# A change to a kernel

A Trainium2 kernel in raw Bass. Each change is traced through the code before it is run; then its result is given, and at the end why.

## The inputs

From the reference program:

~~~python
D_MODEL = 1024
BATCH = 1
SEQ = 256
DEPTH = 1
N_META = 16
D_MIX = D_MODEL
D_HYENA = D_MIX // 2
D_HGRN = D_MIX - D_HYENA
HYENA_ORDER = 2
SHORT_CONV = 3
FILTER_EMB = 33
FILTER_BANDS = (FILTER_EMB - 1) // 2
FILTER_HIDDEN = 64
DECAY_TARGET = 1e-2
FAST_DECAY_PCT = 0.3
SLOW_DECAY_PCT = 1.5
HGRN_HEAD_DIM = 128
HGRN_HEADS = D_HGRN // HGRN_HEAD_DIM
CHUNK = 64
N_GROUPS = 8
EXPERTS_PER_GROUP = 8
N_EXPERTS = N_GROUPS * EXPERTS_PER_GROUP
TOP_K = 2
D_EXPERT = D_MODEL // 2
MOE_BLOCK = 128
D_HYENA_PROJ = (HYENA_ORDER + 1) * D_HYENA
D_HGRN_PROJ = 5 * D_HGRN
D_IN_PROJ = D_HYENA_PROJ + D_HGRN_PROJ
EPS = 1e-6
DEPTH_2 = 2
N_MEM = 256
N_BRANCH = 5
BRANCH_WIDTH = D_MODEL // 2
N_HEADS = 4
HEAD_DIM = BRANCH_WIDTH // N_HEADS
SB_BLOCK = 128
GMLP_BLOCK = 128
GM_GROUPS = 4
CONV_WIDTH = 4
ROPE_BASE = 10000.0
_first_inputs = second_inputs
_narrow_inputs = second_inputs
_drawn_inputs = setup_inputs
def setup_inputs(seed=0):
    out = dict(first_inputs(seed))
    for name, value in second_inputs(seed + 1).items():
        if name != "x":
            out[name + "_2"] = value
    return out
def setup_inputs(seed=0):
    import zlib
    import numpy as np
    out = dict(_drawn_inputs(seed))
    spreads = {}
    factors = {'lb_bwd': 4.615,
     'b_fgate_2': 26.088,
     'hgrn_norm': 3.975,
     'filt_freq': 3.375,
     'hyena_norm': 2.772,
     'norm_ffn': 3.011}
    for name, (base, spread) in spreads.items():
        noise = np.random.default_rng([zlib.crc32(name.encode()), seed]).standard_normal(out[name].shape)
        drawn = base * np.exp(spread * noise) if base else spread * noise
        out[name] = jnp.asarray(drawn.astype(out[name].dtype))
    for name, factor in factors.items():
        out[name] = (out[name] * factor).astype(out[name].dtype)
    return out
~~~

## The kernel

This version passes the check below. Parts that the changes do not touch are left out, as marked.

~~~python
import math
from contextlib import ExitStack
import numpy as np
import concourse.bass as bass
from concourse import mybir
F32 = mybir.dt.float32
I32 = mybir.dt.int32
ALU = mybir.AluOpType
ACT = mybir.ActivationFunctionType
AX = mybir.AxisListType.X
P = 128
D = 1024
# ... lines 13 to 47 left out
WSLOT = 4096
# ... lines 49 to 51 left out
RING = 6
# ... lines 53 to 67 left out
ON_TOKENS = ("sb_v", "ml_v", "rt_v", "gm_v")
# ... lines 69 to 73 left out
U_BANK = (1, 4, 5)
# ... lines 75 to 77 left out
        self.parts, self.at, self.n = [], {}, 0
# ... lines 79 to 82 left out
        self.at[name] = (self.n, a.shape[1])
# ... lines 84 to 123 left out
    for at, kt, qs in ((0, 0, np.arange(SEQ)), (SEQ, 1, np.arange(P, SEQ))):
# ... lines 125 to 197 left out
        self.eng, self.sem, self.base, self.n = eng, sem, 0, 0
# ... lines 199 to 209 left out
    def __init__(self, arena, at=0):
        self.arena, self.at = arena, at
# ... lines 212 to 220 left out
def norm_squares(act, src, squares, done):
    act.activation(squares, src, ACT.Square).then_inc(done, 1)
# ... lines 223 to 229 left out
def build_program(nc, d, spot):
    with ExitStack() as ctx:
        named = {}
        def sem(name):
            if name not in named:
                named[name] = nc.alloc_semaphore(name)
            return named[name]
        ring = ctx.enter_context(nc.sbuf_tensor("ring", [P, RING, WSLOT], F32))
        arena = ctx.enter_context(nc.sbuf_tensor("arena", [P, SHARED_W], F32))
        early = ctx.enter_context(nc.sbuf_tensor("early", [P, WSLOT], F32))
# ... lines 240 to 269 left out
        scratch = ring[:, RING - 2:RING, :].rearrange("p a b -> p (a b)")
# ... lines 271 to 274 left out
        assert m2.at <= 2 * WSLOT
# ... lines 276 to 325 left out
        ly.at = kept_at
        rt_q, rt_k = ly.take(4, SEQ), ly.take(4, SEQ)
        rt_qk = arena[:, kept_at:kept_at + 8 * SEQ]
        ly.at = kept_at + 2 * KD * SEQ
# ... lines 330 to 339 left out
        kept.at = kv_at
# ... lines 341 to 354 left out
        spare = ring[:, RING2:RING, :].rearrange("p a b -> p (a b)")
# ... lines 356 to 380 left out
        assert lw.at <= (RING - RING2) * WSLOT
# ... lines 382 to 386 left out
        lw = Layout(spare, 2 * WSLOT)
        post_sq = lw.take(KD, SEQ)
        merged = lw.take(2, D)
        assert lw.at <= (RING - RING2) * WSLOT
# ... lines 391 to 423 left out
        def unit_slot(u):
            key = unit_key[u]
            return ring[:, SLOT2[key], :] if key < RING2 else ring[:, key, :] if key < RING - 1 else early[:, :]
# ... lines 427 to 430 left out
        def gate_blocks(plan, b):
            lo, hi = (unit_slot(plan.merge_unit + 3 * b + i).rearrange("p (k n) -> p k n", n=D) for i in range(2))
            return lo[:, :, 0:HALF], lo[:, :, HALF:D], hi[:, :, 0:HALF], hi[:, :, HALF:D]
# ... lines 434 to 783 left out
        def layers_act(act):
# ... lines 785 to 787 left out
            for plan in plans:
# ... lines 789 to 791 left out
                def take(name, i, dst, scale=None):
                    j = job(name, i)
                    job_done(act, j)
                    src = ps[:, j % 2, :] if name in ON_TOKENS else ps[:, j % 2, 0:SEQ]
                    if name == "sb_v":
                        scale = pre_col[:, i:i + 1]
                    ins = act.copy(dst, src) if scale is None else act.mul(dst, src, scale)
# ... lines 799 to 991 left out
        def layers_dve(dve):
            vc = Chain(dve, sem("dve_layer_chain"))
            link, tick = vc.link, vc.tick
            for plan in plans:
# ... lines 996 to 1167 left out
                def head_scale(src, tag, y, done):
                    w(f"{tag}_r", 1, 1)
                    link(dve.tensor_tensor(xr(src), xr(src), xr(hn_r), ALU.mult))
                    dve.tensor_tensor(xr(y), xr(y), xr(src), ALU.mult).then_inc(sem(done), 1)
# ... lines 1172 to 1236 left out
                def gather(b, i, out, g, u):
                    w("gate_r", Q, 4 * b + i + 1)
                    if i == 2:
                        w("up_prod", G, 7 * b + 6)
                        src, tile = ps[:, U_BANK[0], :], g
                    else:
                        w("up_q", U, 3 * b + (1, 2, 0, 3)[i])
                        src, tile = u, u
                    if b == 0:
                        dve.tensor_tensor(out, src, g, ALU.mult).then_inc(sem("merged"), 1)
# ... lines 1247 to 1250 left out
                    ins = dve.tensor_tensor(tile, src, g, ALU.mult)
# ... lines 1252 to 1339 left out
        m5 = Layout(ring[:, RING - 3, :])
# ... lines 1341 to 1345 left out
        assert m5.at <= WSLOT
        head_sq, hyena_sq = (spectra[:, i, 0:2, :].rearrange("p a b -> p (a b)").rearrange("p (a b) -> p a b", b=SEQ) for i in range(2))
        def strip_of(n):
            return 4 * UNIT_ORDER[n // 4] + n % 4
        def late_evacuated(eng, n):
            eng.wait_ge(sem("late_out"), n - WOVEN + 1 if n < WOVEN + 4 else 4 + 2 * (n - WOVEN - 3))
        e1 = Layout(arena, free_at)
        xn = e1.take(2, D)
        e1.take(2, NG + NE)
        pick = e1.take(2, NE)
        slot_of = e1.take(2, NE)
        chosen = e1.take(2, NE)
        small = e1.take(24, 16)
        onehot = e1.take(2, P)
        weighted = e1.take(2, P)
        xg = e1.take(KD, P)
        back = e1.take(SEQ)
        gate_e = e1.take(FE)
        mid = e1.take(FE)
        mid_t = e1.take(FE // P, P)
        y_slot = e1.take(D)
        spot_at = free_at + EXPERT_W - FE * 3 - D
        spot_w = arena[:, spot_at:spot_at + WSLOT]
        assert spot_at + WSLOT <= kept_at + 6 * SEQ
        router = Layout(arena, free_at).take(KD, NG + NE)
        assert free_at + KD * (NG + NE) <= forward_end
        tok_col = rstd[:, SEQ:SEQ + 2]
        assert e1.at == free_at + EXPERT_W, e1.at - free_at
        mem_w = [arena[:, at:at + WSLOT] for at in (kept_end, SHARED_W - WSLOT)]
        assert kept_end + WSLOT <= spectra_end - 4 * HALF
        mem_first = spectra[:, 2, :, :].rearrange("p a b -> p (a b)").rearrange("p (a b) -> p a b", b=SEQ)
        mem_sq = [spectra[:, i, 2:4, :].rearrange("p a b -> p (a b)").rearrange("p (a b) -> p a b", b=SEQ) for i in range(2)]
        out_sq = xr(conv[:, 4:HY, :])[:, 0:KD * SEQ].rearrange("p (a b) -> p a b", b=SEQ)
        x_tok = h[:, :, META:T]
        an = a[:, :, 0:SEQ]
        block_one = ExitStack()
        block = block_one.enter_context(nc.Block())
        m6 = Layout(ring[:, RING - 3, :])
        gained = m6.take(KD, T)
        ones_early = m6.take(P)
        eps_early = m6.take(1)
        sum_sq = m6.take(T)
        def job_evacuated(eng, j):
            eng.wait_ge(sem(f"strip_out{j % 2}"), j // 2 + 1)
        def strip_at(j):
            return ps[:, j % 2, 0:T]
        def spectrum_bank(o, i):
            return 2 + (5 * o + i) % 6
        @block.sync
        def _(sp):
            sp.dma_start(xr(h[:, 0:4, :]), d["h"][:, 0:4 * T]).then_inc(sem("in_h0"), 16)
            sp.dma_start(param1, d["param1"]).then_inc(sem("in_param1"), 16)
            first = ring[:, SLOT1[0], :].rearrange("p (s n) -> p s n", s=4)
            for i in range(4):
                sp.dma_start(first[:, i, :], d["w_first"][UNIT_ORDER[0]][:, i * KD * P:(i + 1) * KD * P]).then_inc(sem(f"w1_raw{i}"), 16)
                if i == 0:
                    sp.dma_start(xr(h[:, 4:KD, :]), d["h"][:, 4 * T:KD * T]).then_inc(sem("in_h1"), 16)
                    sp.dma_start(feat[0:33, 0:TZ], d["features"][0:33, 0:TZ]).then_inc(sem("in_feat"), 16)
                    sp.dma_start(fw1[0:33, :], d["filt_w1"]).then_inc(sem("in_feat"), 16)
                    sp.dma_start(fw2[0:64, :], d["filt_w2"]).then_inc(sem("in_feat"), 16)
            for u, unit in enumerate(UNIT_ORDER):
                if u == 0:
                    sp.dma_start(fw3[0:64, :, :], d["filt_w3"].rearrange("k (a b) -> k a b", b=HALF)).then_inc(sem("in_w3"), 16)
                    sp.dma_start(xr(window), d["features"][:, TZ:TZ + 3 * HALF]).then_inc(sem("in_w3"), 16)
                    continue
                if u >= 3:
                    sp.wait_ge(sem("strip"), 4 * (u - 2))
                sp.dma_start(ring[:, SLOT1[u % 3], :], d["w_first"][unit]).then_inc(sem(f"w1_in{u % 3}"), 16)
                if u == 2:
                    sp.dma_start(early[:, :], d["w_experts"][5][:, WSLOT:2 * WSLOT]).then_inc(sem("early_in"), 16)
                if u == 1:
                    sp.dma_start(const, d["const"]).then_inc(sem("in_const"), 16)
                    sp.dma_start(pos_i[:, :], d["positions"].partition_broadcast(P)).then_inc(sem("in_pos"), 16)
                    for l in range(LAYERS):
                        sp.dma_start(param2[:, l * w_param2:(l + 1) * w_param2], d["param2"][l]).then_inc(sem("in_param2"), 16)
                    sp.dma_start(four, d["fourier"]).then_inc(sem("in_four"), 16)
            def expert_pair(v, g, free):
                s = (v + 2) % RING
                sp.wait_ge(sem("unit_free"), free + v + 2)
                src = d["w_experts"][bass.ds(g * 6 + v // 2, 1), :, :].rearrange("a p n -> (a p) n")
                sp.dma_start(ring[:, s:s + 2, :].rearrange("p a n -> p (a n)"), src).then_inc(sem(f"w2_in{s}"), 16)
# ... lines 1427 to 1434 stand in the diff
                s = FIRST_SLOT[v]
                sp.dma_start(ring[:, s, :], unit_rows(v)).then_inc(sem(f"w2_in{s}"), 16)
            sp.wait_ge(sem("z"), 12)
            first_unit(2)
            sp.wait_ge(sem("strip"), STRIPS)
            first_unit(0)
            sp.wait_ge(sem("gate"), NH)
            first_unit(4)
            sp.wait_ge(sem("scan_ps"), 2 * NH)
            first_unit(1)
            sp.wait_ge(sem("mixed_hy"), 4)
            sp.wait_ge(sem("mixed_hg"), NH)
            sp.wait_ge(sem("rstd_mem"), 1)
            sp.dma_start(mem_w[0], d["w_mem"][0]).then_inc(sem("in_mem_w"), 16)
            sp.wait_ge(sem("strip"), STRIPS + 4)
            first_unit(5)
            sp.wait_ge(sem("strip"), STRIPS + KD)
            first_unit(6)
            sp.wait_ge(sem("ss_ffn"), 1)
            sp.dma_start(spot_w, unit_rows(3)).then_inc(sem("spot_in"), 16)
            sp.wait_ge(sem("mem_t0"), KD)
            sp.wait_ge(sem("mem_t1"), KD)
            sp.dma_start(mem_w[1], d["w_mem"][1]).then_inc(sem("in_mem_w"), 16)
            for v, used in ((7, 0), (8, 1), (9, 2), (10, 4)):
                sp.wait_ge(sem("unit_free"), 6 + used + 1)
                first_unit(v)
            for g in range(1, NH + 2):
                for v in range(0, 10, 2):
                    expert_pair(v, g, g * 12 + (g == 1 and v < 4))
                for v in (10, 11):
                    expert_last(v, g, g * 12)
                if g == NH - 1:
                    sp.wait_ge(sem("mem_ps"), NH)
                    sp.dma_start(mem_w[0], d["w_mem"][2]).then_inc(sem("in_mem_w"), 16)
                if g == NH + 1:
                    sp.wait_ge(sem("mem_ps"), NH + 2)
                    sp.dma_start(mem_w[1], d["w_mem"][3]).then_inc(sem("in_mem_w"), 16)
            sp.wait_ge(sem("rounds"), 1)
            n_rounds = sp.value_load(rounds[0:1, 0:1], min_val=1, max_val=SEQ // CAP)
            with sp.Fori(NH + 2, n_rounds * NGRP) as it:
                g = sp.snap(it % NGRP)
                for v in range(0, 10, 2):
                    expert_pair(v, g, it * 12)
                for v in (10, 11):
                    expert_last(v, g, it * 12)
            for u in range(RING2):
                sp.wait_ge(sem("unit_free"), n_rounds * (NGRP * 12) + (SLOT2[u] - 2) % RING + 1)
                layer_unit(sp, u)
        @block.tensor
        def _(pe):
            def weights(n):
                if n < RAW:
                    pe.wait_ge(sem(f"w1_raw{n}"), 16)
                elif n % 4 == 0:
                    pe.wait_ge(sem(f"w1_in{n // 4 % 3}"), 16 * (n // 12 + (n // 4 % 3 > 0)))
                return ring[:, SLOT1[n // 4 % 3], :].rearrange("p (s k m) -> p s k m", s=4, k=KD)[:, n % 4]
            def strip(n):
                w = weights(n)
                if n < WOVEN:
                    if n >= 2:
                        job_evacuated(pe, n - 2)
                    out = strip_at(n)
                else:
                    if n > WOVEN:
                        late_evacuated(pe, n - 1)
                    out = ps[:, 3, 0:T]
                for k in range(KD):
                    if n == 0:
                        pe.wait_ge(sem("gained_mix"), k + 1)
                    last = pe.matmul(out, w[:, k, :], (gained if n < RAW else a)[:, k, :], start=(k == 0), stop=(k == KD - 1))
                last.then_inc(sem("strip"), 1)
            strip(0)
            pe.wait_ge(sem("in_feat"), 48)
            pe.matmul(ps[0:64, 2, 0:TZ], fw1[0:33, :], zT[0:33, :], start=True, stop=True).then_inc(sem("hid"), 1)
            pe.wait_ge(sem("sq_mix"), 1)
            pe.matmul(ps[:, 3, 0:T], ones_early, sum_sq, start=True, stop=True).then_inc(sem("ss_mix"), 1)
            strip(1)
            strip(2)
            pe.wait_ge(sem("hid_act"), 1)
            pe.matmul(ps[0:64, 2, 0:TZ], fw2[0:64, :], hid[0:64, :], start=True, stop=True).then_inc(sem("hid"), 1)
# ... lines 1515 to 1662 left out
                    for k in range(KD):
                        last = pe.matmul(ps[:, 7, 0:SEQ], ones, mem_sq[k // 4][:, k % 4, :], start=(k == 0), stop=(k == KD - 1))
                    last.then_inc(sem("ss_mem"), 1)
                pe.wait_ge(sem("scores"), it + 1)
                pe.wait_ge(sem("state"), it + 1)
                if hd >= 1 and not bwd:
                    pe.wait_ge(sem("head"), hd)
                for c in range(NCH):
                    last = pe.matmul(ps[:, out, c * CHH:(c + 1) * CHH], vt[c][0:CHH, hd * P:(hd + 1) * P],
                                     sc_m[0:CHH, b, c * CHH:(c + 1) * CHH], start=(c == 0 and not bwd), stop=False, skip_group_check=True)
                    if c != (NCH - 1 if bwd else 0):
                        i = c if bwd else c - 1
                        last = pe.matmul(ps[:, out, c * CHH:(c + 1) * CHH], states[:, b, i * P:(i + 1) * P],
                                         f_q[:, b, c * CHH:(c + 1) * CHH], start=False, stop=False, skip_group_check=True)
                last.then_inc(sem("scan_ps"), 1)
                if it == 5:
                    pe.wait_ge(sem("z"), 10)
                    head_sum(0)
                    head_sum(1)
            w_out = [weights(STRIPS + n) for n in range(KD)]
            pe.wait_ge(sem("mixed_hy"), 4)
            pe.wait_ge(sem("mixed_hg"), NH - 1)
            for n in range(4):
                for k in range(KD - 1):
                    pe.matmul(ps[:, 4 + n // 2, n % 2 * SEQ:(n % 2 + 1) * SEQ], w_out[n][:, k, :], mixed(k),
                              start=(k == 0 and n % 2 == 0), stop=False, skip_group_check=True)
                if n == 0:
                    head_sum(NH - 1)
            pe.wait_ge(sem("mixed_hg"), NH)
            pe.sem_inc(sem("unit_free"), 4)
            for n in range(4):
                pe.matmul(ps[:, 4 + n // 2, n % 2 * SEQ:(n % 2 + 1) * SEQ], w_out[n][:, KD - 1, :], mixed(KD - 1),
                          start=False, stop=(n % 2 == 1), skip_group_check=True).then_inc(sem("strip"), 1)
            def route(c):
                pe.wait_ge(sem("gained"), c + 1)
                for tt in range(2):
                    last = pe.matmul(ps[:, 2, tt * (NG + NE):(tt + 1) * (NG + NE)], an[:, c, tt * P:(tt + 1) * P], router[:, c, :],
                                     start=(c == 0 and tt == 0), stop=(c == KD - 1), skip_group_check=True)
                if c == KD - 1:
                    last.then_inc(sem("logits_ps"), 1)
                for tt in range(2):
                    last = pe.transpose(ps[:, (3, 6, 4, 5)[c // 4 * 2 + tt], c % 4 * P:(c % 4 + 1) * P], an[:, c, tt * P:(tt + 1) * P], ident)
                    if c % 4 == 3:
                        last.then_inc(sem("xn_ps"), 1)
                pe.wait_ge(sem("sq_ffn"), c + 1)
                for tt in range(2):
                    last = pe.matmul(ps[:, 7, tt:tt + 1], out_sq[:, c, tt * P:(tt + 1) * P], ones[:, 0:1],
                                     start=(c == 0 and tt == 0), stop=(c == KD - 1), skip_group_check=True)
                if c == KD - 1:
                    last.then_inc(sem("ss_ffn"), 1)
            for n in range(4, KD):
                if n >= 6:
                    job_evacuated(pe, WOVEN + n - 2)
                for k in range(KD):
                    last = pe.matmul(ps[:, n % 2, 0:SEQ], w_out[n][:, k, :], mixed(k), start=(k == 0), stop=(k == KD - 1))
                last.then_inc(sem("strip"), 1)
                if n == 5:
                    pe.wait_ge(sem("in_router"), 16)
                    pe.wait_ge(sem("rstd_mem"), 1)
                    for c in range(4):
                        route(c)
                if n == 6:
                    route(4)
                if n == 7:
                    for c in range(5, KD):
                        route(c)
                    pe.sem_inc(sem("unit_free"), 2)
            pe.wait_ge(sem("chosen"), 1)
            pe.wait_ge(sem("tok_col"), 1)
            pe.matmul(ps[:, 7, 0:NE], C("before"), chosen[:, 0, :], start=True, stop=True)
            pe.matmul(ps[:, 7, NE:2 * NE], ones, chosen[:, 0, :], start=True, stop=False)
            pe.matmul(ps[:, 7, NE:2 * NE], C("before"), chosen[:, 1, :], start=False, stop=True)
            pe.matmul(ps[:, 7, 2 * NE:3 * NE], ones, chosen[:, 0, :], start=True, stop=False)
            pe.matmul(ps[:, 7, 2 * NE:3 * NE], ones, chosen[:, 1, :], start=False, stop=True).then_inc(sem("slots_ps"), 1)
            def scatter(it, q):
                pe.wait_ge(sem("y_slot"), 4 * it + q + 1)
                for k in (2 * q, 2 * q + 1):
                    last = pe.matmul(ps[:, 4 + q, (k % 2) * SEQ:(k % 2 + 1) * SEQ], y_slot[:, k * P:(k + 1) * P], back,
                                     start=True, stop=True)
                last.then_inc(sem("scatter_ps"), 1)
# ... lines 1743 to 1749 stand in the diff
                    pe.wait_ge(sem("spot_in"), 16)
                    return spot_w
                elif v == 11:
                    pe.wait_ge(sem("early_in"), 16)
                    pe.sem_inc(sem("w2_in0"), 16)
                    return early[:, :]
                else:
                    pe.wait_ge(sem(f"w2_in{s}"), 32 if v >= 7 else 16)
                return ring[:, s, :]
            def expert_group(it, mem_job=None):
                if mem_job == 0:
                    pe.wait_ge(sem("xn"), 4)
                    pe.wait_ge(sem("first_hot"), 1)
                else:
                    pe.wait_ge(sem("onehot"), it + 1)
                    pe.wait_ge(sem("scattered"), 4 * it)
                for k in range(KD):
                    for tt in range(2):
                        last = pe.matmul(ps[:, 4 + k // 4, (k % 4) * P:(k % 4 + 1) * P], xn[:, tt, k * P:(k + 1) * P],
                                         onehot[:, tt, :], start=(tt == 0), stop=(tt == 1))
                last.then_inc(sem("gather_ps"), 1)
                if mem_job == 0:
                    pe.wait_ge(sem("onehot"), 1)
                for tt in range(2):
                    last = pe.transpose(ps[:, 7, tt * P:(tt + 1) * P], weighted[:, tt, :], ident)
                last.then_inc(sem("back_ps"), 1)
                for v in range(8):
                    if v in (0, 2):
                        pe.wait_ge(sem("xg"), 2 * it + 1 + v // 2)
                    w = expert_weights(it, v, mem_job == 0).rearrange("p (k e n) -> p k e n", k=2, n=FE)
                    for k in range(2):
                        for e in range(GRP):
                            last = pe.matmul(ps[CAP * e:CAP * (e + 1), v // 4, :], xg[:, (v % 4) * 2 + k, CAP * e:CAP * (e + 1)],
                                             w[:, k, e, :], start=(v % 4 == 0 and k == 0), stop=(v % 4 == 3 and k == 1))
                    last.then_inc(sem("unit_free"), 1)
                    if v == 3 and mem_job is not None:
                        l, n = mem_job // (NH + 2), mem_job % (NH + 2)
                        pe.wait_ge(sem("in_mem_w"), 32 if l == 0 else 48 if n < NH else 64)
                        pe.wait_ge(sem(f"mem_t{l}"), KD)
                        tokens = an if l else mem_t0
                        t = mem_w[n // NH].rearrange("p (s k m) -> p s k m", s=4, k=KD)
                        for k in range(KD):
                            if n < NH:
                                last = pe.matmul(ps[:, 6, 0:SEQ], t[:, n, k, :], tokens[:, k, :], start=(k == 0), stop=(k == KD - 1))
                            else:
                                m = n - NH
                                last = pe.matmul(ps[:, 6, :], tokens[:, k, m * P:(m + 1) * P], t[:, :, k, :], start=(k == 0), stop=(k == KD - 1))
                        last.then_inc(sem("mem_ps"), 1)
                pe.wait_ge(sem("mid"), it + 1)
                if mem_job is not None:
                    pe.wait_ge(sem("mem_kv"), mem_job + 1)
                for c in range(FE // P):
                    last = pe.transpose(ps[:, 6, c * P:(c + 1) * P], mid[:, c * P:(c + 1) * P], ident)
                last.then_inc(sem("mid_ps"), 1)
                pe.wait_ge(sem("mid_t"), it + 1)
                for v in range(8, 12):
                    if v > 8:
                        scatter(it, v - 9)
# ... lines 1808 to 1813 stand in the diff
                    last.then_inc(sem("unit_free"), 1)
                scatter(it, 3)
            for it in range(PEELED):
                expert_group(it, it)
            pe.wait_ge(sem("rounds"), 1)
            n_rounds = pe.value_load(rounds[0:1, 0:1], min_val=1, max_val=SEQ // CAP)
            with pe.Fori(PEELED, n_rounds * NGRP) as it:
                expert_group(it)
        @block.scalar
        def _(act):
            ac = Chain(act, sem("act_chain"))
            act.preload_act_table_set(LN_EXP)
            for k in range(KD):
                if k % 4 == 0:
                    act.wait_ge(sem(f"in_h{k // 4}"), 16)
                act.activation(a[:, k, :], h[:, k, :], ACT.Square).then_inc(sem("squares"), 1)
            act.wait_ge(sem("ss_mix"), 1)
            norm_rstd(act, ac, rstd, ps[:, 3, 0:T], D, eps_early, sem("rstd_mix"))
            act.wait_ge(sem("hid_arg"), 1)
            act.activation(hid[0:64, :], hid[0:64, :], ACT.Sin).then_inc(sem("hid_act"), 1)
            def log_forget(it):
                hd, bwd, b = it // 2, it % 2, it % 2
                act.activation(f_rel[:, b, :], hg[:, 4 + 4 * bwd + hd, :], ACT.Ln, bias=lb[:, bwd, 0, hd:hd + 1],
                               scale=lb[:, bwd, 1, hd:hd + 1]).then_inc(sem("log_f"), 1)
            def scan_exp(it):
                b = it % 2
                act.wait_ge(sem("cum"), it + 1)
                act.activation(f_q[:, b, :], f_rel[:, b, :], ACT.Exp).then_inc(sem("scan_exp"), 1)
                act.activation(f_kk[:, b, :], f_rel[:, b, :], ACT.Exp, scale=-1.0).then_inc(sem("scan_exp"), 1)
                act.activation(decay[:, b, :], decay[:, b, :], ACT.Exp).then_inc(sem("scan_exp"), 1)
            def conv_stage(n):
                o, part = n // 8, n % 8 - 1
                if part in (0, 1):
                    act.wait_ge(sem("uf_ps"), 3 * o + part + 1)
                    if o:
                        act.wait_ge(sem("conv_ps"), 4)
                    act.copy(uf[:, 1, part, :], ps[:, FOLD_BANK[part][1], :]).then_inc(sem("odd_in"), 1)
            act.wait_ge(sem("hid_arg"), 2)
            act.activation(hid[0:64, :], hid[0:64, :], ACT.Sin).then_inc(sem("hid_act"), 1)
            act.wait_ge(sem("in_const"), 16)
            for n in range(RAW, WOVEN + 1):
                j = strip_of(n)
                if n == 20:
                    act.wait_ge(sem("strip_out0"), 7)
                    log_forget(0)
                if n == 21:
                    scan_exp(0)
                if n == LEAD:
                    for o in range(2):
                        act.wait_ge(sem("spectrum_ps"), 2 * o + 1)
                        for part in range(2):
                            act.copy(spectra[:, 1, 2 * o + part, :], ps[:, spectrum_bank(o, 2 * part + 1), :]).then_inc(sem("odd_part"), 1)
                        act.wait_ge(sem("spectrum_ps"), 2 * o + 2)
                        act.copy(spectra[:, 2, 2 * o, :], ps[:, spectrum_bank(o, 4), :]).then_inc(sem("spectrum_rest"), 1)
                    act.wait_ge(sem("rope_arg"), 2)
                    act.activation(xr(rope), xr(rope), ACT.Sin).then_inc(sem("rope"), 1)
                    act.preload_act_table_set(LN_EXP)
                    act.wait_ge(sem("lb_diff"), 1)
                    act.activation(lb[:, :, 0, :], lb[:, :, 0, :], ACT.Exp).then_inc(sem("lb_exp"), 1)
                act.wait_ge(sem("strip"), n + 1)
                if n == WOVEN:
                    act.wait_ge(sem("convolved"), 5)
                    act.copy(padded[:, j % 4, 1:T + 1], ps[:, 3, 0:T]).then_inc(sem("late_out"), 1)
                elif j < HY:
                    act.wait_ge(sem("convolved"), j - 3)
                    act.copy(padded[:, j % 4, 1:T + 1], strip_at(n)).then_inc(sem(f"strip_out{n % 2}"), 1)
                elif 24 <= j < 28:
                    act.copy(hg[:, j - HY, :], strip_at(n)).then_inc(sem(f"strip_out{n % 2}"), 1)
                else:
                    act.activation(sig[:, n % 2, :], strip_at(n), ACT.Exp, scale=-1.0).then_inc(sem("strip_exp"), 1)
                if n >= LEAD and n % 2:
                    conv_stage((n - LEAD) // 2)
            for c in range(NCH):
                act.wait_ge(sem("vt_ps"), c + 1)
                act.copy(vt[c][0:CHH, :], ps[0:CHH, VT_BANK[c], :]).then_inc(sem("vt"), 1)
            def head_squares(hd):
                act.wait_ge(sem("head"), hd + 1)
                act.activation(head_sq[:, hd, :], hg[:, 4 + hd, META:T], ACT.Square).then_inc(sem("sq_head"), 1)
            def head_rstd(hd):
                act.wait_ge(sem("ss_head"), hd + 1)
# ... lines 1894 to 1969 left out
            def expert_group(it, mem_job=None):
# ... lines 1971 to 1974 left out
                if mem_job is not None:
                    act.wait_ge(sem("mem_ps"), mem_job + 1)
                    l, n = mem_job // (NH + 2), mem_job % (NH + 2)
# ... lines 1978 to 1990 left out
        def _(dve):
# ... lines 1992 to 1995 left out
            def short_conv(j):
# ... lines 1997 to 2000 left out
                src = padded[:, j % 4, :]
                y = conv[:, j, :]
                link(dve.tensor_scalar(y, src[:, 0:T], P1("conv_w", j), P1("conv_b", j), ALU.mult, ALU.add))
                link(dve.scalar_tensor_tensor(y, src[:, 1:T + 1], P1("conv_w", HY + j), y, ALU.mult, ALU.add))
                dve.scalar_tensor_tensor(y, src[:, 2:T + 2], P1("conv_w", 2 * HY + j), y, ALU.mult, ALU.add).then_inc(sem("convolved"), 1)
# ... lines 2006 to 2308 left out
            def of_group(v, tt, g):
                return v[:, tt, bass.ds(g * GRP, GRP)].unsqueeze(2).to_broadcast([P, GRP, CAP])
# ... lines 2311 to 2334 left out
            with dve.Fori(0, n_rounds) as r:
                with dve.Fori(0, NGRP) as g:
# ... lines 2337 to 2342 left out
                    for tt in range(2):
                        mc.tick(dve.scalar_tensor_tensor(hot(tt), slots, C("turn")[:, bass.ds(g, 1)], of_group(slot_of, tt, following), ALU.add, ALU.is_equal))
# ... lines 2345 to 2388 left out
INPUTS = ["const", "fourier", "features", "param1", "filt_w1", "filt_w2", "filt_w3", "h", "w_first", "router",
          "w_experts", "w_mem", "positions", "mem", "w_layers", "param2", "late", "w_if", "gm_ws", "gm_rows"]
# ... lines 2391 to 2394 left out
def units(s):
    return s.reshape(-1, 4, P, KD * P).transpose(0, 2, 1, 3).reshape(-1, P, WSLOT)
def expert_units(gate, up, down):
    out = np.empty((NGRP, 12, P, WSLOT), np.float32)
    for i, w in enumerate((gate, up)):
        out[:, 4 * i:4 * i + 4] = np.asarray(w).reshape(NGRP, GRP, 4, 2, P, FE).transpose(0, 2, 4, 3, 1, 5).reshape(NGRP, 4, P, WSLOT)
    out[:, 8:] = np.asarray(down).reshape(NGRP, GRP, 4, P, 4, SEQ).transpose(0, 4, 3, 2, 1, 5).reshape(NGRP, 4, P, WSLOT)
    return out.reshape(NGRP * 6, 2, P, WSLOT).transpose(0, 2, 1, 3).reshape(NGRP * 6, P, 2 * WSLOT)
def layout(a):
# ... lines 2404 to 2413 left out
    out["w_experts"] = expert_units(a["w_gate"][0], a["w_up"][0], a["w_down"][0])
# ... lines 2415 to 2428 left out
    for l in range(LAYERS):
# ... lines 2430 to 2437 left out
        for n in MERGE_ORDER:
            gate = w_in[:, mg + n * D:mg + (n + 1) * D].reshape(2, 4, P, D).transpose(0, 2, 1, 3).reshape(2, P, WSLOT)
            up = a["w_up_2"][l][n].reshape(4, P, D).transpose(1, 0, 2).reshape(1, P, WSLOT)
# ... lines 2441 to 2467 left out
~~~

## The check

Each version is built for the chip and then run in the instruction-level simulator with its race detector on. The run must end, and the outputs must be finite and agree with the reference within bounds. A version can fail by a data race, a semaphore race, a deadlock, NaN or inf, wrong values, a read of memory that it has not written, or a refusal by the build. The simulator fills memory that was never written with NaN and refuses most reads of bytes that still belong to an earlier tile.

## Change 1, to the kernel above

~~~diff
--- before.py
+++ after.py
@@ -1427,8 +1427,11 @@
             def expert_last(v, g, free):
                 s = (v + 2) % RING
                 sp.wait_ge(sem("unit_free"), free + v + 1)
-                src = d["w_experts"][bass.ds(g * 6 + v // 2, 1), :, v % 2 * WSLOT:(v % 2 + 1) * WSLOT].rearrange("a p n -> (a p) n")
-                sp.dma_start(ring[:, s, :], src).then_inc(sem(f"w2_in{s}"), 16)
+                for i in range(1 if v == 10 else 2):
+                    lo, hi = (0, WSLOT) if v == 10 else (i * WSLOT // 2, (i + 1) * WSLOT // 2)
+                    at = v % 2 * WSLOT
+                    src = d["w_experts"][bass.ds(g * 6 + v // 2, 1), :, at + lo:at + hi].rearrange("a p n -> (a p) n")
+                    sp.dma_start(ring[:, s, lo:hi], src).then_inc(sem(f"w2_in{s}"), 16)
             def unit_rows(v):
                 return d["w_experts"][v // 2][:, v % 2 * WSLOT:(v % 2 + 1) * WSLOT]
             def first_unit(v):
@@ -1743,7 +1746,7 @@
             def expert_weights(it, v, first):
                 s = FIRST_SLOT.get(v) if first else (v + 2) % RING
                 if not first and v == 11:
-                    pe.wait_ge(sem("w2_in1"), it * 16 + 16)
+                    pe.wait_ge(sem("w2_in1"), it * 32)
                 elif not first:
                     pe.wait_ge(sem(f"w2_in{s // 2 * 2}"), it * 32 + (v // RING + 1) * 16)
                 elif v == 3:
@@ -1808,6 +1811,8 @@
                     w = expert_weights(it, v, mem_job == 0).rearrange("p (c e n) -> p c e n", c=4, n=SEQ)
                     q = v - 8
                     for c in range(4):
+                        if v == 11 and c == 2 and mem_job != 0:
+                            pe.wait_ge(sem("w2_in1"), it * 32 + 16)
                         for e in range(GRP):
                             last = pe.matmul(ps[CAP * e:CAP * (e + 1), 2 + q % 2, 0:SEQ], mid_t[:, c, CAP * e:CAP * (e + 1)],
                                              w[:, c, e, :], start=(c == 0), stop=(c == 3))
~~~

### Trace

1. The hunks, in order.
 - `expert_last`: for v=10 one full DMA as before; for v=11 two DMAs of 2048 columns each, both into slot s=(11+2)%6=1, each adding 16 to `w2_in1`. Slot for v=10 is 0, semaphore `w2_in0`.
 - `expert_weights`: the wait for a non-first v=11 changes from `it * 16 + 16` to `it * 32`.
 - Down-projection loop: at v=11, c=2, `mem_job != 0`, a new wait `w2_in1 >= it * 32 + 16`.

2. Bytes and shapes. For v=11, at=WSLOT=4096; source columns 4096:6144 and 6144:8192, destination `ring[:, 1, 0:2048]` and `2048:4096`. The PE view is "p (c e n)" with c=4, n=SEQ=256, so e=4 and one c is 1024 columns. c=0,1 read 0:2048, c=2,3 read 2048:4096. The halves line up with the point of the new wait.

3. What else adds to `w2_in1`? `first_unit(v)` puts 16 on `w2_in{FIRST_SLOT[v]}`. The table FIRST_SLOT is not printed. In the passing code the wait at it=1 is 32: g=1 adds one 16 for v=11, so 16 must come before, during the first group. Pairs use s even: v=0→2, 2→4, 4→0, 6→2, 8→4, so none touches w2_in1. Then the first-group contribution may be 16 or 32: `expert_weights` has `32 if v >= 7 else 16`, which means a slot loaded twice in the first group reaches 32.

4. Is slot 1 loaded once or twice in the first group? First-group loads are v=2,0,4,1,5,6 and then 7,8,9,10; v=3 goes to `spot_w`, and v=11 to `early`. The reloads of 7,8,9,10 wait for used units 0,1,2,4, so each takes the slot of that unit. Six slots hold 0,1,2,4,5,6, one each; four are reused, and those of 5 and 6 are used once.
 The even semaphores must reach, at it=1 for v<6, `32 + 16` = 48, so even slots carry 32 from the first group. For slot 0 the PE adds 16 itself: `pe.sem_inc(sem("w2_in0"), 16)` at v=11, so slot 0 is loaded once. Slots 2 and 4 are loaded twice. Of odd slots 1, 3, 5, two are loaded twice and one once. The passing wait of 32 at it=1 for v=11 with base B gives B+16: it requires B=16 for exactness; with B=32 it would be met early, before the g=1 load, a race in a passing kernel. So slot 1 is loaded once, B=16.

5. New counts. After group it, `w2_in1` = 16 + 32*it. First half of group it: 16+32(it-1)+16 = 32*it. At it=1: 32, then 48. The new waits are 32 and 48, at it=2 64 and 80, at the middle trip it=6 192 and 208. Totals match, so no deadlock by count.

6. Can the first wait be met by different increments? Two DMAs in flight share one semaphore. `sp.dma_start` for i=0 and i=1 are issued back to back with no wait between. The Trainium skill, on DMA and why the increment is 16, says that each participating SDMA engine posts +1 as its own share lands, and that with two DMAs in flight on one semaphore an intermediate threshold may pass before the first has fully landed, because the second's early engine completions fill the count.
 At it=1 the base is 16; the wait for 32 needs 16 increments, which can come from say 12 of the first half and 4 of the second.

7. Does anything order the two? The issuing SP loop has no wait between i=0 and i=1; the only wait is `unit_free` before both. The two halves have the same partition split, so per-engine shares may usually finish in order, but the same page says completion is not FIFO per issuing queue, and that nothing orders DMAs across engines. PE matmuls for c=0 could then read columns still being written.

8. Do earlier waits cover it? Original use had one DMA per wait on `w2_in1`; reload of v=11 in the next group waits `unit_free`, which follows the c=2 wait on PE, so groups do not overlap on this semaphore. The wait at 32*it+16 takes the full total and is sound. `w2_in0` for v=10 is unchanged, one increment.

9. `unit_free` counts are untouched: one increment after v=11's loops. For it=0, `early` is read, and `mem_job != 0` skips the new wait; in the Fori loop mem_job is None, so the wait runs with `it` as register expression, as the existing waits do. Layer units loaded afterwards are on other waits in lines left out; the printed code shows no `w2_in1` use there.

10. The finding: the `it * 32` wait sits between two unordered concurrent increments on one semaphore. It arises at it=1 already, before any value would be compared. The race detector would be expected to report a semaphore race there; the data race on slot 1 is its consequence.

Verdict before the run: it fails with a semaphore race (chance of passing: 7 in 100).

### Result

The version failed with a semaphore race.

~~~text
SemaphoreRace: PE (I-1602) waits for semaphore $136 w2_in1 >= 32, which can be met by SP (I-128) (incremented it to 32) and also by SP (I-129) (incremented it to 48): on hardware the wait may pass after either.
~~~

## Trying a fix

Steps 6 and 10 found it: PE's wait `w2_in1` >= 32 stands at it=1, where I-128 and I-129 are SP's two half loads, unordered and raising it to 32 and 48. The first half needs its own semaphore; the second keeps `w2_in1` at its former counts.

~~~diff
--- before.py
+++ after.py
@@ -1432,5 +1432,5 @@
                     at = v % 2 * WSLOT
                     src = d["w_experts"][bass.ds(g * 6 + v // 2, 1), :, at + lo:at + hi].rearrange("a p n -> (a p) n")
-                    sp.dma_start(ring[:, s, lo:hi], src).then_inc(sem(f"w2_in{s}"), 16)
+                    sp.dma_start(ring[:, s, lo:hi], src).then_inc(sem("w2_half" if v == 11 and i == 0 else f"w2_in{s}"), 16)
             def unit_rows(v):
                 return d["w_experts"][v // 2][:, v % 2 * WSLOT:(v % 2 + 1) * WSLOT]
@@ -1747,5 +1747,5 @@
                 s = FIRST_SLOT.get(v) if first else (v + 2) % RING
                 if not first and v == 11:
-                    pe.wait_ge(sem("w2_in1"), it * 32)
+                    pe.wait_ge(sem("w2_half"), it * 16)
                 elif not first:
                     pe.wait_ge(sem(f"w2_in{s // 2 * 2}"), it * 32 + (v // RING + 1) * 16)
@@ -1813,5 +1813,5 @@
                     for c in range(4):
                         if v == 11 and c == 2 and mem_job != 0:
-                            pe.wait_ge(sem("w2_in1"), it * 32 + 16)
+                            pe.wait_ge(sem("w2_in1"), it * 16 + 16)
                         for e in range(GRP):
                             last = pe.matmul(ps[CAP * e:CAP * (e + 1), 2 + q % 2, 0:SEQ], mid_t[:, c, CAP * e:CAP * (e + 1)],
~~~

Group 1 brings `w2_half` to 16 and `w2_in1` from 16 to 32, and both waits ask exactly that; each later group adds 16 to each. The next increments follow `unit_free`, which PE raises only after both waits, so neither count can be met early. Any left-out user of `w2_in1` sees its old totals. The new risk is one more allocated semaphore and left-out code that might need to know of it, which weighs little. Chance of passing: 92 in 100.

The patched version passed the check.

The run confirms that the race is gone, and the check found no second fault behind it; the patched version was not run on a chip. The patch cures the fault: each half of unit 11 is waited for on its own semaphore. It keeps the split load and the early start on c=0 and c=1, and gives up one more semaphore. The printed lines show no other place to mend.

## Why change 1 failed

An increment that a wait for a count does not count is safe when it is ordered after the wait, or after the increments that the wait counted. The increments of the second half are ordered after neither. The message names both DMAs, and the Trainium skill's page on DMA gives the mechanism: early engine completions of the second DMA fill the count of the first. Before the change one DMA per group added to `w2_in1`, and the next one waited on `unit_free`.

A chip could give wrong values. The page reports stale data observed on trn2 with a shared semaphore, and here the c=0 and c=1 matmuls could read columns of slot 1 that have not landed. That this kernel does so is not run.

The trace in hindsight. The forecast was right, and steps 4 to 7 decide it: the base of 16, the two thresholds, and two DMAs with nothing between them.

Step 4 rested on the unprinted `FIRST_SLOT` and inferred the base from the passing kernel's exactness; the message's counts settle it. Step 9's remark on layer units leaned on left-out lines; the patched version passed with `w2_in1` back at its former totals, so it does not test that remark. Step 5 calls it=6 the middle trip, but `sp.Fori(NH + 2, ...)` starts there with four heads, so it is the first trip of that loop; the counts given for it are right.

To carry over. When one DMA is split in two so that a consumer can start on the first part, check that each part waited for separately has its own semaphore, or that the later part is issued only after the earlier one has landed or been waited for; while both can be in flight unordered, an intermediate count on a shared semaphore does not say which part landed.
